# A change to a kernel

A Trainium2 kernel in Tile. Each change is traced through the code before it is run; then its result is given, and at the end why.

## The inputs

From the reference program:

~~~python
D_MODEL = 1024
BATCH = 1
SEQ = 256
DEPTH = 2
N_MIXERS = 2
N_MLA_LAYERS = (DEPTH + 1) // 2
N_SB_LAYERS = DEPTH // 2
BLOCK_Q = 128
EPS = 1e-6
MLA_HEADS = 8
MLA_Q_LORA = 384
MLA_KV_LORA = 256
MLA_NOPE = 128
MLA_ROPE = 64
MLA_V = 128
ROPE_THETA = 10000.0
POS_OFFSET_MAX = 4096
SB_HEADS = 8
SB_HEAD_DIM = D_MODEL // SB_HEADS
MEM_LEN = 256
MEM_HEADS = 4
MEM_HEAD_DIM = 128
D_FF = 4 * D_MODEL
NEG_BIG = -1e30
N_A_LAYERS = DEPTH // 2
N_B_LAYERS = DEPTH - N_A_LAYERS
ALPHA = (2.0 * DEPTH) ** 0.25
BETA = (8.0 * DEPTH) ** -0.25
LN_EPS = 1e-5
NEG_INF = -1e30
RET_HEADS = 4
RET_QK_DIM = D_MODEL // RET_HEADS
RET_V_DIM = 2 * D_MODEL // RET_HEADS
RET_CHUNK = 128
RET_IN = 2 * RET_HEADS * RET_QK_DIM + 2 * RET_HEADS * RET_V_DIM
NSA_HEADS = 16
NSA_GROUPS = 4
NSA_REP = NSA_HEADS // NSA_GROUPS
NSA_HEAD_DIM = D_MODEL // NSA_HEADS
N_BRANCH = 3
CMP_STRIDE = 16
CMP_LEN = 2 * CMP_STRIDE
CMP_HIDDEN = 256
SLC_BLOCK = 64
SLC_TOPK = 16
WINDOW = 512
Q_BLOCK = 128
def setup_inputs(seed=0):
    out = dict(first_inputs(seed))
    for name, value in second_inputs(seed + 1).items():
        if name != "x":
            out[name + "_2"] = value
    return out
def setup_inputs(seed=0):
    import zlib
    import numpy as np
    out = dict(_drawn_inputs(seed))
    spreads = {}
    factors = {'norm_mix': 3.725,
     'norm_cross': 8.0,
     'norm_mem': 7.554,
     'mla_g_q': 8.0,
     'mla_g_kv': 5.909,
     'ada_b_2': 3.32,
     'kv_ada_b_2': 29.213,
     'cmp_pe_2': 8.0,
     'cmp_b1_2': 62.566}
    for name, (base, spread) in spreads.items():
        noise = np.random.default_rng([zlib.crc32(name.encode()), seed]).standard_normal(out[name].shape)
        drawn = base * np.exp(spread * noise) if base else spread * noise
        out[name] = jnp.asarray(drawn.astype(out[name].dtype))
    for name, factor in factors.items():
        out[name] = (out[name] * factor).astype(out[name].dtype)
    return out
~~~

## The kernel

This version passes the check below. Parts that the changes do not touch are left out, as marked.

~~~python
import math
from contextlib import ExitStack
import numpy as np
import concourse.bass as bass
from concourse import mybir
F32 = mybir.dt.float32
F32R = mybir.dt.float32r
F16 = mybir.dt.float16
I32 = mybir.dt.int32
U32 = mybir.dt.uint32
AF = mybir.ActivationFunctionType
ALU = mybir.AluOpType
AX = mybir.AxisListType
PSUM = bass.MemoryType.PSUM
P = 128
S = 256
# ... lines 17 to 22 left out
TWO_PI = 2.0 * math.pi
H_MLA, QL, KVL, ROPE = 8, 384, 256, 64
RET_H, RET_DV = 4, 512
NSA_G, NSA_R, HD, CMP_N = 4, 4, 64, 15
PEER_H, NK, TOPK = 8, 128, 16
PART = 64
GROUP = 4
EARLY = 32
W_SCALE = 1024.0
RAW_BUFS = 4
CONV_BUFS = 4
AHEAD = 4
STAGES = ("mla", "cross0", "mlp0", "sb", "cross1", "mlp1", "final", "ret", "peer0", "nsa", "peer1")
def _tiles(w, cols):
    k = w.shape[0] // P
    out = []
    for c in cols:
        t = w[:, c].reshape(k, P, P)
        out.append(t)
    return np.concatenate(out, axis=0)
def _grans(blocks):
    n, p, c = blocks.shape
    per = 1024 // c
# ... lines 46 to 49 left out
def _pack_t(w, cols=None, group=0):
    if cols is None:
        cols = [slice(i * P, (i + 1) * P) for i in range(w.shape[1] // P)]
    t = _tiles(w, cols)
    if group:
        k = w.shape[0] // P
# ... lines 56 to 58 left out
def _pack_v(w, width=512):
    k, n = w.shape[0] // P, w.shape[1] // width
# ... lines 61 to 64 left out
def _consts():
# ... lines 66 to 77 left out
    ok = (np.arange(CMP_N) * 16 + 31)[None, None, :] <= t[:, :, None]
    parts["cneg"] = np.where(ok, 0.0, NEG).transpose(1, 0, 2).reshape(P, 2 * CMP_N)
    parts["cok"] = ok.astype(f).transpose(1, 0, 2).reshape(P, 2 * CMP_N)
    cols, arrs, at = {}, [], 0
    for n, a in parts.items():
        cols[n] = (at, at + a.shape[1])
        at += a.shape[1]
        arrs.append(np.asarray(a, dtype=f))
    return np.ascontiguousarray(np.concatenate(arrs, axis=1)), cols
def _ret_tables():
# ... lines 88 to 90 left out
    ang = np.arange(S, dtype=f)[:, None] * theta[None, :]
    cos = np.cos(ang.astype(np.float64)).T
    sin = np.sin(ang.astype(np.float64)).T
# ... lines 94 to 105 left out
def _rope_cols():
    f = np.float32
    inv = (f(10000.0) ** (-np.arange(0, ROPE, 2, dtype=f) / f(ROPE))).astype(f)
    ph = np.zeros(P)
    ph[:64] = 0.5 * math.pi
    ph[64:96] = math.pi
    return np.stack([np.tile(inv, 4), ph, ph / TWO_PI], axis=1).astype(f)
def _vectors(a):
    parts = [
# ... lines 115 to 120 left out
        ("cmp_pe", a["cmp_pe_2"].reshape(2, 16, 2, HD).transpose(2, 3, 0, 1).reshape(P, 32)),
# ... lines 122 to 124 left out
    for n, v in parts:
        VEC[n] = (at, at + v.shape[1])
        at += v.shape[1]
    return np.ascontiguousarray(np.concatenate([v for _, v in parts], axis=1))
def pack(a):
# ... lines 130 to 132 left out
    o["pos"] = np.ascontiguousarray(np.broadcast_to(a["positions"], (P, S)))
    o["crow"] = np.ascontiguousarray(np.broadcast_to(a["c_2"], (P, D)))
    o["vec"] = _vectors(a)
    o["consts"] = _consts()[0]
# ... lines 137 to 177 left out
    hcol = lambda g, r: np.arange((g * NSA_R + r) * HD, (g * NSA_R + r + 1) * HD)
# ... lines 179 to 183 left out
    w1 = a["cmp_w1_2"].reshape(2, 16, 2, HD, 256)
    o["cmp_w1"] = np.ascontiguousarray(w1.transpose(0, 2, 3, 1, 4).reshape(2, P, 16 * 256))
    w2 = a["cmp_w2_2"].reshape(2, 2, P, HD)
# ... lines 187 to 265 left out
class TileSum:
    def __init__(self, k, ps, n, start=True):
        self.k, self.ps, self.n, self.start = k, ps, n, start
    def square(self, i, src):
        sq = self.k.act.tile([P, S], F32, name="sq", bufs=2)
        self.k.nc.scalar.activation(sq, src, AF.Square)
        self.add(i, sq)
    def add(self, i, x):
# ... lines 274 to 277 left out
        elif i < self.n - 1:
# ... lines 279 to 281 left out
            k.nc.gpsimd.tensor_tensor(self.acc, prev, x, op=ALU.add)
# ... lines 283 to 286 left out
            k.later(lambda: mm(self.ps, k.ones, x, start=False, stop=True, skip_group_check=True))
class Kern:
    def __init__(self, tc, aps, ctx):
# ... lines 290 to 295 stand in the diff
        for g in list(self.bg):
            try:
                next(g)
# ... lines 299 to 324 left out
    def c(self, name):
        a, b = self.ccols[name]
        return self.const[:, a:b]
# ... lines 328 to 333 left out
        mm(ps, wh, xh, start=start, stop=False)
        mm(ps, wh, xl, start=False, stop=False)
        mm(ps, wl, xh, start=False, stop=stop)
    def lin_head(self, name, xh, xl, kt, evac, psum, tag, pre=None, look=5, hook=None):
        banks = []
# ... lines 339 to 380 left out
    def lin_v(self, name, xh, xl, kt, cg, evac):
        mm = self.nc.tensor.matmul
        self.run_posts()
        for g in range(cg):
            pt = []
            for b in range(2):
                ps = self.ps.tile([P, 512], F32, name="lin")
                pt.append(ps)
            d = self.due()
            for i in range(kt):
                wh, wl = self.ws.block(name, 512)
                for b in range(2):
                    t = slice(b * P, (b + 1) * P)
                    mm(pt[b], xh[:, i, t], wh, start=i == 0, stop=False)
                    mm(pt[b], xl[:, i, t], wh, start=False, stop=False)
                    mm(pt[b], xh[:, i, t], wl, start=False, stop=i == kt - 1)
            for f in d:
                f()
            for b in range(2):
                evac(g, b, pt[b])
    def split(self, h, l, src, scale=None):
        vec = self.nc.vector
        self.run_posts()
        if scale is None:
# ... lines 405 to 409 left out
    def rstd(self, ps, n, eps, pool, name, width=S, out=None):
        nc = self.nc
        v = pool.tile([P, width], F32, name="meanc", bufs=1)
        nc.vector.tensor_scalar(v, ps, 1.0 / n, eps, op0=ALU.mult, op1=ALU.add)
        return self.rstd_of(v, pool, name, width, out)
    def rstd_of(self, v, pool, name, width=S, out=None):
# ... lines 416 to 423 left out
        nc.vector.scalar_tensor_tensor(r, t, 1.5, y, op0=ALU.add, op1=ALU.mult)
        return r
    def setup(self):
        nc, ctx, tc = self.nc, self.ctx, self.tc
        cp = ctx.enter_context(tc.tile_pool(name="const", bufs=1))
# ... lines 429 to 432 left out
        self.const = cp.tile([P, arr.shape[1]], F32, name="consts")
        self.vec = cp.tile([P, self.a["vec"].shape[1]], F32, name="vecs")
# ... lines 435 to 439 left out
    def early_load(self, u):
# ... lines 441 to 443 left out
            x(0, 2)
        elif u == 1:
# ... lines 446 to 458 stand in the diff
    def rope_table(self, room):
        nc = self.nc
# ... lines 461 to 485 stand in the diff
    def silu_c(self):
        nc = self.nc
# ... lines 488 to 490 left out
        yield
        yield
        nc.scalar.activation(e, self.crow, AF.Exp, scale=-1.0)
        yield
        nc.scalar.activation(e, e, AF.Ln, bias=1.0)
        yield
        nc.scalar.activation(e, e, AF.Exp, scale=-1.0)
        nc.vector.tensor_tensor(self.crow, self.crow, e, op=ALU.mult)
    def ada_gen(self):
        nc, pool = self.nc, self.adap
        yield from self.silu_c()
        yield
        crow = self.crow
        tiles = {}
        for j in range(112 + 2):
# ... lines 506 to 509 left out
            if j >= 2:
                t = tiles.pop(j - 2)
                nc.vector.tensor_tensor_reduce(out=t, in0=t, in1=crow, scale=1.0, scalar=0.0,
                                               op0=ALU.mult, op1=ALU.add, accum_out=self.mod[:, j - 2:j - 1])
            yield
            if j % 4:
                yield
        a, b = VEC["ada_b"][0], VEC["kv_ada_b"][1]
        nc.vector.tensor_tensor(self.mod, self.mod, self.vec[:, a:b], op=ALU.add)
        for c0 in (8, 32, 48 + 8, 48 + 32, 96 + 8):
            nc.vector.tensor_scalar(self.mod[:, c0:c0 + 8], self.mod[:, c0:c0 + 8], 1.0, None, op0=ALU.add)
    def norm_begin(self, gname, gi, kts=KT, tag="x", pool=None, bank="sum"):
        st = {}
        pool = pool or self.act
# ... lines 524 to 530 stand in the diff
    def norm_tile(self, st, n, src):
        st["sum"].square(n, src)
        if st["g"]:
            self.split(st["h"][:, n, :], st["l"][:, n, :], src, self.v(st["g"], st["gi"] + n))
    def norm_finish(self, st, n, name, out=None, flush=True):
# ... lines 536 to 538 left out
    def resid(self, name, oh, ol, kt, nxt, scale=None, pre=None):
        nc = self.nc
        def evac(n, ps):
            x = self.X[:, n, :]
            if scale is None:
                nc.vector.tensor_tensor(x, ps, x, op=ALU.add)
            else:
                t = self.act.tile([P, S], F32, name="modt", bufs=2)
                nc.vector.tensor_tensor(t, ps, scale, op=ALU.mult)
                nc.vector.tensor_tensor(x, t, x, op=ALU.add)
            if nxt is not None:
# ... lines 550 to 553 left out
    def late(self, st, n, name, flush=True):
# ... lines 555 to 560 left out
    def soft_causal(self, ps, scale, pool, sb=3):
# ... lines 562 to 566 left out
        for i, sl in enumerate((slice(0, P), slice(P, 384))):
            nc.vector.tensor_tensor_reduce(out=s[:, sl], in0=ps[:, sl], in1=cm[:, sl], scale=1.0, scalar=-3e38,
                                           op0=ALU.add, op1=ALU.max, accum_out=mx[:, i:i + 1])
# ... lines 570 to 574 left out
    def soft_norm(self, s, sm, gate=None):
# ... lines 576 to 578 left out
        if gate is not None:
            nc.vector.tensor_tensor(sm, sm, gate, op=ALU.mult)
        for i, sl in enumerate((slice(0, P), slice(P, 384))):
            nc.vector.tensor_scalar(s[:, sl], s[:, sl], sm[:, i:i + 1], None, op0=ALU.mult)
# ... lines 583 to 589 stand in the diff
        nc.scalar.copy(r, pt[:, :n * P])
# ... lines 591 to 597 stand in the diff
        o = self.out_bank()
        mm(o, v0, pT[:, 0:256], start=True, stop=False)
        mm(o[:, P:], v1, pT[:, 256:384], start=False, stop=True)
        return o
    class Pipe:
# ... lines 603 to 627 left out
        def gen(self):
            while self.q:
                self.run()
# ... lines 631 to 637 stand in the diff
            cq = self.norm_begin("g_q", 0, 3, "cq", mp)
            ckv = self.norm_begin("g_kv", 0, 2, "ckv", mp, bank="o")
            krot = mp.tile([P, S], F32, name="krot")
# ... lines 641 to 646 left out
            def evac(n, p):
                if n < 3:
                    self.norm_tile(cq, n, p)
                elif n < 5:
# ... lines 651 to 655 left out
            def lat_norms(n):
                if n == 4:
# ... lines 658 to 664 left out
                        nc.vector.scalar_tensor_tensor(v[:, j, :], st["ps"], 1.0 / m, r2, op0=ALU.mult, op1=ALU.mult)
                    nc.vector.tensor_scalar(v, v, EPS, None, op0=ALU.add)
# ... lines 667 to 673 left out
            def pre(i):
                self.norm_tile(st, i, self.X[:, i, :])
            self.lin_head("mla_dkv", st["h"], st["l"], KT, evac, self.ps, "lin", pre=pre)
# ... lines 677 to 683 stand in the diff
                if g == 1 and b == 0:
                    self.cols(self.mem_r, self.mem_col)
                nc.scalar.activation(V[:, b, g * 512:(g + 1) * 512], p, AF.Copy, scale=rkcol[:, b:b + 1])
# ... lines 687 to 691 left out
            scale = (P + ROPE) ** -0.5
            oh = mp.tile([P, KT, S], F32R, name="oh")
            ol = mp.tile([P, KT, S], F32R, name="ol")
# ... lines 695 to 701 stand in the diff
                return self.soft_causal(p, scale, mp)
            def tr(h, s):
                return self.transp(s, 3, mp)
            def out(h, pT):
                c = slice(h * P, (h + 1) * P)
                o = self.pv(pT, V[:, 0, c], V[:, 1, c])
                self.split(oh[:, h, :], ol[:, h, :], o)
# ... lines 709 to 728 left out
    def mem_load(self):
        self.memn = self.mempool.tile([P, KT, S], F32, name="memn")
        self.nc.sync.dma_start(self.memn, self.a["memT"])
    def mem_k(self, i, hook=None):
        nc = self.nc
        mp = self.mempool
        mk = self.memkv.tile([P, 4, S], F32, name="memk", bufs=2)
        if i == 0:
            st = self.norm_begin("norm_mem", 0, pool=mp, tag="m", bank="s")
# ... lines 738 to 750 left out
        if self.mem_r is None:
            self.mem_r = self.norm_finish(st, D, "memr", self.mempool)
            self.mem_col = self.mempool.tile([P, 2], F32, name="memcol")
# ... lines 754 to 760 stand in the diff
    def mem_v(self, i):
        mv = self.memkv.tile([P, 2, 512], F32, name="memv", bufs=2)
        self.mv = getattr(self, "mv", []) + [mv]
# ... lines 764 to 766 left out
    def cross(self, i):
        nc, tc = self.nc, self.tc
        st = self.nxt
        rs = self.late(st, D, "rs")
        mm = nc.tensor.matmul
        scale = P ** -0.5
        with tc.tile_pool(name="cross", bufs=1, reuse_waits="tile") as mp:
# ... lines 774 to 780 stand in the diff
                sm = mp.tile([P, 2], F32, name="sm", bufs=5)
                s = mp.tile([P, 2, S], F32, name="ss", bufs=3)
                nc.vector.tensor_reduce(mx, p.rearrange("p (b k) -> p b k", b=2), axis=AX.X, op=ALU.max)
# ... lines 784 to 788 left out
            def norm(s, sm):
                nc.vector.reciprocal(sm, sm)
                for b in range(2):
# ... lines 792 to 798 stand in the diff
                                            s[:, b, m * P:(m + 1) * P], self.ident)
                r = mp.tile([P, 512], F32, name="pT", bufs=2)
                nc.scalar.copy(r, pt)
                return r
            def out(h, pT):
                o = self.out_bank()
                for m in range(2):
                    mm(o, self.mv[i][:, m, h * P:(h + 1) * P], pT[:, m * S:(m + 1) * S], start=m == 0, stop=m == 1)
                self.split(oh[:, h, :], ol[:, h, :], o)
# ... lines 808 to 824 left out
        st = self.nxt
# ... lines 826 to 846 left out
    def sb(self):
        nc, tc = self.nc, self.tc
        st = self.nxt
# ... lines 850 to 852 left out
        with tc.tile_pool(name="sb", bufs=1, reuse_waits="tile") as mp:
# ... lines 854 to 860 left out
                nc.scalar.activation(V[:, b, g * 512:(g + 1) * 512], p, AF.Copy, scale=rcol[:, b:b + 1])
            self.lin_v("sb_v", st["h"], st["l"], KT, 2, evac_v)
            oh = mp.tile([P, KT, S], F32R, name="oh")
# ... lines 864 to 870 stand in the diff
                e = mp.tile([P, 384], F32, name="e", bufs=2)
                sp = mp.tile([P, 384], F32, name="sp", bufs=3)
# ... lines 873 to 876 left out
                nc.vector.scalar_tensor_tensor(sp, z, 0.0, e, op0=ALU.max, op1=ALU.add)
                for c0 in (0, 256):
                    nc.gpsimd.affine_select(sp[:, c0:c0 + P], sp[:, c0:c0 + P], pattern=[[1, P]],
                                            compare_op=ALU.is_gt, fill=0.0, base=0, channel_multiplier=-1)
# ... lines 881 to 887 stand in the diff
                mm(p[:, 256:384], tril, sp[:, 256:384], start=True, stop=True)
                return z, p
# ... lines 890 to 896 left out
            def out(h, a):
                c = slice(h * P, (h + 1) * P)
# ... lines 899 to 905 stand in the diff
                    t = mp.tile([P, S], F32, name=f"qk{j}", bufs=2)
                    dst.append(t)
# ... lines 908 to 916 left out
    def modulate(self, h, l, src, sc, sh, n, eng=None):
        t = self.act.tile([P, S], F32, name="modt", bufs=2)
        (eng or self.nc.vector).tensor_scalar(t, src, self.modcol(sc, n), self.modcol(sh, n), op0=ALU.mult, op1=ALU.add)
# ... lines 920 to 922 left out
        st = self.nxt
# ... lines 924 to 937 left out
    def ret(self):
# ... lines 939 to 941 left out
        with tc.tile_pool(name="ret", bufs=1, reuse_waits="tile") as mp:
# ... lines 943 to 953 left out
                nc.vector.tensor_scalar(m, m, 1.0 / RET_DV, None, op0=ALU.mult)
                nc.vector.tensor_scalar(v, v, m, None, op0=ALU.subtract)
# ... lines 956 to 962 stand in the diff
                    mm(p[:, 256:384], k[:, j, P:], q[:, j, P:], start=j == 0, stop=j == 1)
                a = mp.tile([P, 384], F32, name="a", bufs=2)
# ... lines 965 to 971 stand in the diff
                    sq = self.act.tile([P, S], F32, name="sq", bufs=2)
                    nc.scalar.activation(sq, o, AF.Square)
                    nc.vector.tensor_copy(on[:, h * 4 + d, :], o)
                    mm(pss, self.ones, sq, start=d == 0, stop=d == 3)
                return pss
            def norm(h, pss):
                r = self.rstd(pss, RET_DV, LN_EPS, self.act, "rs")
# ... lines 979 to 982 left out
            for h in range(RET_H):
# ... lines 984 to 986 left out
                def evac(n, p):
# ... lines 988 to 999 left out
                    nc.vector.tensor_tensor(dst[:, 1, :], dst[:, 1, :], t2, op=ALU.add)
# ... lines 1001 to 1014 left out
    def ln_cols(self):
# ... lines 1016 to 1021 left out
        for j, (c, sc, sh) in enumerate(((0, 32, 24), (1, 104, 96), (1, 56, 48), (2, 80, 72))):
# ... lines 1023 to 1026 left out
            nc.vector.tensor_tensor(t[:, 2 * j + 1, :], t[:, 2 * j + 1, :], self.mod[:, sh:sh + KT], op=ALU.add)
# ... lines 1028 to 1035 left out
    def ln_in(self, n, ps, layer, which):
        x = self.X[:, n, :]
        self.nc.vector.scalar_tensor_tensor(x, ps, self.modcol(layer * 48 + which * 24 + 16, n), x,
                                            op0=ALU.mult, op1=ALU.add)
        self.ln_s.add(n, x)
        self.ln_q.square(n, x)
    def ln_stats(self):
# ... lines 1043 to 1048 left out
            nc.gpsimd.tensor_tensor(self.X[:, n, :], self.X[:, n, :], mean, op=ALU.subtract)
        nc.vector.tensor_tensor(m2, mean, mean, op=ALU.mult)
        nc.vector.scalar_tensor_tensor(m2, self.ln_ps[:, 1, :], 1.0 / D, m2, op0=ALU.mult, op1=ALU.subtract)
# ... lines 1052 to 1058 stand in the diff
    def ln_tile(self, n):
        x = self.X[:, n, :]
        self.nc.vector.tensor_tensor(x, x, self.ln_r, op=ALU.mult)
    def ln_map(self, n, h, l, ab):
# ... lines 1063 to 1067 left out
        nc.vector.tensor_scalar(t, x, a, b, op0=ALU.mult, op1=ALU.add)
        nc.vector.tensor_tensor(l[:, n, :], t, h[:, n, :].bitcast(F32), op=ALU.subtract)
    def ln_x(self, n, c):
        x = self.X[:, n, :]
        i = c * KT + n
        self.nc.gpsimd.tensor_scalar(x, x, self.lnx[:, 0, i:i + 1], self.lnx[:, 1, i:i + 1], op0=ALU.mult, op1=ALU.add)
    def ln_store(self, c, store):
        nc = self.nc
        for n in range(KT):
# ... lines 1077 to 1080 left out
            else:
                nc.vector.tensor_scalar(x, x, self.v("ln_g", c * KT + n), self.v("ln_b", c * KT + n),
                                        op0=ALU.mult, op1=ALU.add)
            store(n)
    def peer(self, layer):
# ... lines 1086 to 1095 left out
        self.ps_es.close()
# ... lines 1097 to 1103 left out
        pw = es.enter_context(tc.tile_pool(name="pw", bufs=2, space=PSUM, reuse_waits="tile"))
# ... lines 1105 to 1143 left out
        def tile2(shape, dt, name):
            r = []
            for b in range(2):
                t = tp.tile(shape, dt, name=f"{name}{b}", bufs=1)
                r.append(t)
            return r
        def route():
            done = 0
            while done < 32:
# ... lines 1153 to 1156 left out
                yield
# ... lines 1158 to 1161 left out
            for b in range(2):
                s2 = sv[b].rearrange("p (h c) k -> p h c k", c=2)
                nc.gpsimd.tensor_tensor(comb[b], s2[:, :, 0, :].unsqueeze(3).to_broadcast([P, 8, TOPK, TOPK]),
                                        s2[:, :, 1, :].unsqueeze(2).to_broadcast([P, 8, TOPK, TOPK]), op=ALU.add)
                nc.vector.tensor_copy(sif[b], si[b])
            yield
            yield
            for b in range(2):
                for h in range(8):
                    top16(cv[b][:, h, :], ci[b][:, h, :], comb[b][:, h, :, :].rearrange("p a b -> p (a b)"))
                    yield
# ... lines 1173 to 1178 left out
            for j in range(2):
                for b in range(2):
# ... lines 1181 to 1190 left out
                    yield
                yield
                for b in range(2):
                    nc.vector.tensor_reduce(ix[j][b], ohf[b], axis=AX.X, op=ALU.add)
                    yield
# ... lines 1196 to 1199 left out
            yield
            for b in range(2):
                nc.scalar.activation(w[b], w[b], AF.Exp)
            yield
            for b in range(2):
                nc.vector.tensor_reduce(sm[b], w[b], axis=AX.X, op=ALU.add)
                nc.vector.reciprocal(sm[b], sm[b])
                nc.vector.tensor_tensor(w[b], w[b], sm[b].unsqueeze(2).to_broadcast([P, 8, TOPK]), op=ALU.mult)
            yield
            yield
            pt = []
            for b in range(2):
                t = pw.tile([P, 512], F32, name="w")
                pt.append(t)
                for i, src in enumerate((ix[0][b], ix[1][b], w[b].rearrange("p h k -> p (h k)"))):
                    nc.tensor.transpose(t[:, i * P:(i + 1) * P], src, self.ident)
            yield
            for b in range(2):
                cols = slice(b * P, (b + 1) * P)
                t = pt[b]
# ... lines 1220 to 1225 left out
            yield
# ... lines 1227 to 1231 left out
        def u_chunks(c0, c1, dst, per=None):
# ... lines 1233 to 1242 left out
        def w_gen(part, segs, ab):
            TB = 8
# ... lines 1245 to 1257 left out
            def product(i):
                A, B = live.pop(i)
                pt = pw.tile([P, TB, PART], F32, name="w")
                for t in range(TB):
                    for j in range(2):
                        mm(pt[:, t, :], A[:, :, t], B[:, j, :, t], start=j == 0, stop=j == 1)
                live[i] = pt
# ... lines 1265 to 1269 left out
            for i in range(n + 2):
# ... lines 1271 to 1276 left out
                yield
# ... lines 1278 to 1326 left out
        ps = pw.tile([P, 2, S], F32, name="w")
# ... lines 1328 to 1332 left out
    def nsa(self):
        nc, tc = self.nc, self.tc
        mm = nc.tensor.matmul
        with ExitStack() as es:
# ... lines 1337 to 1354 left out
            for c in range(2):
                z = mp.tile([P, NSA_G, CMP_N, 16], F32, name=f"Z{c}")
# ... lines 1357 to 1359 left out
            vp = mp.tile([P, 2, 2, NSA_G, P], F32, name="vp")
            nc.gpsimd.memset(vp, 0.0)
            hid = mp.tile([P, 2, 2, NSA_G, CMP_N], F32, name="hid")
            kc = mp.tile([P, 2, 2, CMP_N], F32, name="kc")
            nc.gpsimd.memset(kc, 0.0)
            vc = mp.tile([CMP_N, NSA_G, P], F32, name="vc")
# ... lines 1366 to 1368 left out
            def windows(src, lo, par):
                base = src[lo:lo + 64, par:par + 1]
                return bass.AP(tensor=base.tensor, offset=base.offset, ap=[list(base.ap[0]), [16, CMP_N], [2, 16]])
            def zbuild(c, p, swapped):
                for e in range(2):
                    for par in range(2):
# ... lines 1375 to 1377 left out
                        nc.vector.tensor_tensor(Z[c][lo:lo + 64, 2 * p + e], windows(src, lo, par),
                                                pe.unsqueeze(1).to_broadcast([64, CMP_N, 16]), op=ALU.add)
            def evac_k(n, p):
# ... lines 1381 to 1387 stand in the diff
                else:
                    for e in range(2):
# ... lines 1390 to 1393 left out
            def evac_v(g, b, p):
                pr = p.rearrange("p (b g f) -> p b g f", b=2, g=NSA_G)
# ... lines 1396 to 1405 left out
                    mm(pg[:, b, :48], h1[1][:, i, t], wh[:, :48], start=False, stop=False, **kw)
                    mm(pg[:, b, :48], h1[0][:, i, t], wl[:, :48], start=False, stop=i == KT - 1, **kw)
# ... lines 1408 to 1425 stand in the diff
            self.logexp()
            oh = mp.tile([P, KT, S], F32R, name="kh")
# ... lines 1428 to 1430 left out
            def gate(j, e, br):
                h = (2 * (j // 4) + e) * NSA_R + j % 4
# ... lines 1433 to 1439 stand in the diff
                s = mp.tile([P, 2, 2, CMP_N], F32, name="cs", bufs=3)
                mx = mp.tile([P, 4], F32, name="cmx", bufs=2)
                sf = s.rearrange("p e b n -> p (e b) n")
                for e in range(2):
                    nc.vector.tensor_tensor(s[:, e], ps[:, e, :, :CMP_N], cneg, op=ALU.add)
                nc.vector.tensor_reduce(mx, sf, axis=AX.X, op=ALU.max)
                nc.vector.tensor_tensor(sf, sf, mx.unsqueeze(2).to_broadcast([P, 4, CMP_N]), op=ALU.subtract)
# ... lines 1447 to 1449 left out
                nc.vector.tensor_reduce(mx, sf, axis=AX.X, op=ALU.add)
# ... lines 1451 to 1453 left out
                    nc.vector.tensor_tensor(mx[:, 2 * e:2 * e + 2], mx[:, 2 * e:2 * e + 2], gate(j, e, 0), op=ALU.mult)
                nc.vector.tensor_tensor(sf, sf, mx.unsqueeze(2).to_broadcast([P, 4, CMP_N]), op=ALU.mult)
# ... lines 1456 to 1469 stand in the diff
                pT = mp.tile([CMP_N, 512], F32, name="pcT", bufs=3)
                nc.scalar.copy(pT, pt)
                return pT
# ... lines 1473 to 1485 left out
            def s0(it, _):
                kind, j, q, e, br = it
                if kind == "c":
                    return cmp_soft(j, q)
                return dense_soft(j, e, br, q)
            def sn(it, x):
                kind, j, q, e, br = it
                return x if kind == "c" else self.soft_norm(*x, gate=gate(j, e, 1 + br))
            def s1(it, x):
                kind, j, q, e, br = it
                return cmp_tr(x) if kind == "c" else self.transp(x, 3, mp, tb=4)
            def s2(it, x):
                kind, j, q, e, br = it
                if kind == "c":
# ... lines 1500 to 1503 left out
            def evac_q(n, p):
                q = mp.tile([P, S], F32, name="q", bufs=3)
                nc.scalar.activation(q, p, AF.Copy, scale=HD ** -0.5)
# ... lines 1507 to 1516 left out
def plan_of(stages, a):
    def wt(name):
        return name, [a[name][g] for g in range(a[name].shape[0])]
# ... lines 1520 to 1528 left out
    per = {
        "mla": [wt("mla_dkv"), wt("xa_k0"), wt("mla_v"), wt("mla_heads"), wt("xa_v0"), wt("mla_o")],
        "cross0": [wt("xa_q0"), wt("xa_k1"), wt("xa_v1"), wt("xa_o0")],
        "mlp0": [wt("mlp_in0"), wt("mlp_out0")],
        "sb": [wt("sb_v"), wt("sb_qk"), wt("sb_o")],
        "cross1": [wt("xa_q1"), wt("xa_o1")],
# ... lines 1535 to 1542 left out
def body(tc, aps, out, stages=STAGES):
    nc = tc.nc
    with ExitStack() as ctx:
# ... lines 1546 to 1550 left out
        k.ps_es = k.open_ps()
        b1 = ExitStack()
        k.memkv = b1.enter_context(tc.tile_pool(name="memkv", bufs=1))
        k.adap = b1.enter_context(tc.tile_pool(name="ada", bufs=1))
# ... lines 1555 to 1560 stand in the diff
            k.logexp()
            k.bg.append(k.ada_gen())
        for s in stages:
            if s == "mla":
                k.mla()
            elif s == "sb":
# ... lines 1567 to 1572 left out
            elif s[:5] == "cross":
                k.cross(int(s[5]))
                mem.close()
            elif s[:3] == "mlp":
                k.mlp(int(s[3]))
            elif s == "final":
# ... lines 1579 to 1582 left out
            elif s == "ret":
# ... lines 1584 to 1589 left out
                    for n in range(KT):
                        k.modulate(k.h1[0][:, n, :], k.h1[1][:, n, :], k.X[:, n, :], 8, 0, n)
                    k.scale_x()
# ... lines 1593 to 1599 stand in the diff
        store = lambda n: nc.sync.dma_start(out[:, n, :], k.X[:, n, :])
        norms = {"ret": 0, "peer0": 1, "nsa": 2, "peer1": 3}
        if last in norms:
# ... lines 1603 to 1611 left out
        k.ps_es.close()
def kernel(**inputs):
# ... lines 1614 to 1618 left out
    aps = {n: nc.dram_tensor("in_" + n, v.shape, mybir.dt.from_np(v.dtype), kind="ExternalInput").ap()
           for n, v in arrays.items()}
    out = nc.dram_tensor("out", (P, KT, S), F32, kind="ExternalOutput").ap()
# ... lines 1622 to 1626 left out
~~~

## The check

Each version is built for the chip and then run in the instruction-level simulator with its race detector on. The run must end, and the outputs must be finite and agree with the reference within bounds. A version can fail by a data race, a semaphore race, a deadlock, NaN or inf, wrong values, a read of memory that it has not written, or a refusal by the build. The simulator fills memory that was never written with NaN and refuses most reads of bytes that still belong to an earlier tile. Tile gives a tile its slot at its first write; tiles of one tag take their slots in the order in which the code first writes them, while other ready work may be reordered; a deadlock over slots is found when the kernel is built. The race detector takes semaphore waits and drains, with what follows from them, as order. Queue order serves between TensorE's matmuls and transposes, except in the row-tile case below; on another engine it does not order a compute instruction's write after an earlier compute instruction's read, whatever the distance. It also counts as data races, when nothing orders them, two engines on one PSUM bank and 32-partition quadrant, reads included; two matmuls from different row tiles of one tiling mode into one bank and quadrant; and two Pool instructions in which different Q7 cores both read or both write the same 16 partitions, the cores being counted from each operand's start partition. A wait on an engine's compute instruction covers its earlier compute instructions. Most reads of SBUF or PSUM bytes last written under another tensor's name are refused, padding included.

## Change 1, to the kernel above

~~~diff
--- before.py
+++ after.py
@@ -290,6 +290,7 @@
         self.tc, self.nc, self.a, self.ctx = tc, tc.nc, aps, ctx
         self.defer = []
         self.posts = []
+        self.pos = None
         self.bg = []
         self.pool_share = 4
     def tick(self):
@@ -446,13 +447,22 @@
             x(2, 4)
             x(4, 6)
             x(6, 8)
+        elif u == 3 and self.pos is not None:
+            self.nc.sync.dma_start(self.pos, self.a["pos"])
         elif u == 3:
             self.nc.sync.dma_start(self.const, self.a["consts"])
     def iota_table(self):
         nc, cp = self.nc, self.cp
         self.iota8 = cp.tile([P, P, 8], F16, name="iota8")
         nc.vector.tensor_copy(self.iota8, self.c("iota").unsqueeze(2).to_broadcast([P, P, 8]))
-    def open_ps(self):
+    def bank(self, kind, shape):
+        if self.turns and kind != "sum":
+            t = self.ps.tile(shape, F32, name="a", bufs=4)
+        else:
+            t = self.ps.tile(shape, F32, name=kind, bufs=2 if kind == "s" else 1)
+        return t
+    def open_ps(self, turns=True):
+        self.turns = turns
         es = ExitStack()
         self.ps = es.enter_context(self.tc.tile_pool(name="ps", bufs=3, space=PSUM, reuse_waits="tile"))
         return es
@@ -461,25 +471,27 @@
         self.cs = self.mempool.tile([P, S], F32, name="cs")
         inv, ph, pht = (self.v("rope", i) for i in range(3))
         ang, t = room[:, 0:S], room[:, S:2 * S]
-        pos = room[:, 2 * S:3 * S].bitcast(I32)
-        nc.sync.dma_start(pos, self.a["pos"])
-        yield
-        nc.vector.tensor_copy(ang, pos)
-        nc.vector.tensor_scalar(ang, ang, inv, None, op0=ALU.mult)
-        yield
-        nc.vector.tensor_scalar(t, ang, 1.0 / TWO_PI, pht, op0=ALU.mult, op1=ALU.add)
-        nc.vector.tensor_scalar(t, t, 12582912.0, None, op0=ALU.add)
-        yield
-        nc.vector.tensor_scalar(t, t, -12582912.0, None, op0=ALU.add)
+        pos = self.pos
+        v = nc.vector
         c1 = 6.28125
         rest = TWO_PI - c1
         c2 = float(np.float32(round(rest * 2 ** 21) / 2 ** 21))
         c3 = rest - c2
+        yield
+        nc.sync.dma_start(self.const, self.a["consts"])
+        yield
+        self.mem_load()
+        v.tensor_copy(ang, pos)
+        v.tensor_scalar(ang, ang, inv, None, op0=ALU.mult)
+        v.tensor_scalar(t, ang, 1.0 / TWO_PI, pht, op0=ALU.mult, op1=ALU.add)
+        v.tensor_scalar(t, t, 12582912.0, None, op0=ALU.add)
+        yield
+        v.tensor_scalar(t, t, -12582912.0, None, op0=ALU.add)
         for cst in (c1, c2, c3):
-            nc.vector.scalar_tensor_tensor(ang, t, -cst, ang, op0=ALU.mult, op1=ALU.add)
-            yield
-        nc.vector.tensor_scalar(ang, ang, ph, None, op0=ALU.add)
-        nc.vector.tensor_scalar(ang, ang, 3.1415925, -3.1415925, op0=ALU.min, op1=ALU.max)
+            v.scalar_tensor_tensor(ang, t, -cst, ang, op0=ALU.mult, op1=ALU.add)
+        yield
+        v.tensor_scalar(ang, ang, ph, None, op0=ALU.add)
+        v.tensor_scalar(ang, ang, 3.1415925, -3.1415925, op0=ALU.min, op1=ALU.max)
         yield
         nc.scalar.activation(self.cs, ang, AF.Sin)
         self.logexp()
@@ -524,7 +536,7 @@
         if gname:
             st["h"] = pool.tile([P, kts, S], F32R, name=tag + "h", bufs=1)
             st["l"] = pool.tile([P, kts, S], F32R, name=tag + "l", bufs=1)
-        st["ps"] = self.ps.tile([P, S], F32, name=bank, bufs={"sum": 1, "o": 1, "s": 2}[bank])
+        st["ps"] = self.bank(bank, [P, S])
         st["g"], st["gi"], st["kts"] = gname, gi, kts
         st["sum"] = TileSum(self, st["ps"], kts)
         return st
@@ -583,7 +595,7 @@
         return s
     def transp(self, s, n, pool, name="pT", tb=2):
         nc = self.nc
-        pt = self.ps.tile([P, 512], F32, name="t", bufs=1)
+        pt = self.bank("t", [P, 512])
         for i in range(n):
             nc.tensor.transpose(pt[:, i * P:(i + 1) * P], s[:, i * P:(i + 1) * P], self.ident)
         r = pool.tile([P, n * P], F32, name=name, bufs=tb)
@@ -591,7 +603,7 @@
         return r
     def out_bank(self):
         self.run_posts()
-        o = self.ps.tile([P, S], F32, name="o", bufs=1)
+        o = self.bank("o", [P, S])
         return o
     def pv(self, pT, v0, v1):
         mm = self.nc.tensor.matmul
@@ -631,7 +643,6 @@
                 yield
     def mla(self):
         nc, tc, ps = self.nc, self.tc, self.ps
-        self.mem_load()
         st = self.norm_begin("norm_mix", 0, bank="s")
         rs = self.late(st, D, "rs", flush=False)
         with tc.tile_pool(name="mla", bufs=1, reuse_waits="tile") as mp:
@@ -677,7 +688,7 @@
             self.lin_t("mla_dkv", st["h"], st["l"], KT, 6, evac, first=GROUP)
             def evac_v(g, b, p):
                 if g == 0 and b == 0:
-                    pk = self.ps.tile([P, S], F32, name="o", bufs=1)
+                    pk = self.bank("o", [P, S])
                     nc.tensor.matmul(pk, self.c("dup"), kpe, start=True, stop=True)
                     nc.scalar.copy(krot, pk)
                     self.cols(rr["k"], rkcol)
@@ -695,7 +706,7 @@
             mm = nc.tensor.matmul
             def scores(h, qk):
                 qn, qp, kn = qk
-                p = self.ps.tile([P, 512], F32, name="s", bufs=2)
+                p = self.bank("s", [P, 512])
                 for qs, sl, ks in ((slice(0, P), slice(0, P), slice(0, P)), (slice(P, S), slice(P, 384), slice(0, S))):
                     mm(p[:, sl], qn[:, qs], kn[:, ks], start=True, stop=False)
                     mm(p[:, sl], qp[:, qs], krot[:, ks], start=False, stop=True)
@@ -754,7 +765,7 @@
         for n in range(4):
             nc.gpsimd.tensor_tensor(mk[:, n, :], mk[:, n, :], self.mem_r, op=ALU.mult)
     def cols(self, r, dst):
-        pt = self.ps.tile([P, 512], F32, name="t", bufs=1)
+        pt = self.bank("t", [P, 512])
         for j in range(2):
             self.nc.tensor.transpose(pt[:, j * P:(j + 1) * P], r[:, j * P:(j + 1) * P], self.ident)
         self.nc.vector.tensor_copy(dst, pt.rearrange("p (j k) -> p j k", k=P)[:, :2, 0])
@@ -774,7 +785,7 @@
             oh = mp.tile([P, 4, S], F32R, name="coh")
             ol = mp.tile([P, 4, S], F32R, name="col")
             def scores(h, q):
-                p = self.ps.tile([P, 512], F32, name="s", bufs=2)
+                p = self.bank("s", [P, 512])
                 for b in range(2):
                     mm(p[:, b * S:(b + 1) * S], q[:, b * P:(b + 1) * P], self.mk[i][:, h, :], start=True, stop=True)
                 mx = mp.tile([P, 2], F32, name="mx", bufs=5)
@@ -792,7 +803,7 @@
                     nc.vector.tensor_scalar(s[:, b, :], s[:, b, :], sm[:, b:b + 1], None, op0=ALU.mult)
                 return s
             def tr(h, s):
-                pt = self.ps.tile([P, 512], F32, name="t", bufs=1)
+                pt = self.bank("t", [P, 512])
                 for m in range(2):
                     for b in range(2):
                         nc.tensor.transpose(pt[:, m * S + b * P:m * S + (b + 1) * P],
@@ -864,7 +875,7 @@
             ol = mp.tile([P, KT, S], F32R, name="ol")
             def scores(h, qk):
                 q, k = qk
-                p = self.ps.tile([P, 512], F32, name="s", bufs=2)
+                p = self.bank("s", [P, 512])
                 mm(p[:, 0:256], k[:, 0:P], q, start=True, stop=True)
                 mm(p[:, 256:384], k[:, P:], q[:, P:], start=True, stop=True)
                 z = mp.tile([P, 384], F32, name="z", bufs=4)
@@ -881,7 +892,7 @@
                 return z, sp
             def sums(h, zs):
                 z, sp = zs
-                p = self.ps.tile([P, 512], F32, name="t", bufs=1)
+                p = self.bank("t", [P, 512])
                 tril = self.c("tril")
                 mm(p[:, 0:256], tril, sp[:, 0:256], start=True, stop=False)
                 mm(p[:, P:256], self.ones, sp[:, 256:384], start=False, stop=True)
@@ -899,7 +910,7 @@
                 o = self.pv(a, V[:, 0, c], V[:, 1, c])
                 self.split(oh[:, h, :], ol[:, h, :], o)
             pipe = self.Pipe([lambda h, _: scores(*h), lambda h, s: sums(h, s), lambda h, t: weights(*t),
-                              lambda h, t: out(h[0], t)], (2, 1, 1))
+                              lambda h, t: out(h[0], t)], (2, 1, 2))
             for h in range(8):
                 dst = []
                 for j in range(2):
@@ -956,7 +967,7 @@
             self.lin_v("ret_v", xh, xl, KT, 4, evac_v)
             def scores(h, qk):
                 q, k = qk
-                p = self.ps.tile([P, 512], F32, name="s", bufs=2)
+                p = self.bank("s", [P, 512])
                 for j in range(2):
                     mm(p[:, 0:256], k[:, j, 0:P], q[:, j, :], start=j == 0, stop=j == 1)
                 for j in range(2):
@@ -965,7 +976,7 @@
                 nc.vector.tensor_tensor(a, p[:, :384], tab[:, 512 + h * 384:512 + (h + 1) * 384], op=ALU.mult)
                 return a
             def out(h, a):
-                pss = self.ps.tile([P, S], F32, name="sum", bufs=1)
+                pss = self.bank("sum", [P, S])
                 for d in range(4):
                     c = slice(h * 512 + d * P, h * 512 + (d + 1) * P)
                     o = self.pv(a, V[:, 0, c], V[:, 1, c])
@@ -1052,7 +1063,7 @@
         nc.vector.tensor_scalar(m2, m2, 0.0, LN_EPS, op0=ALU.max, op1=ALU.add)
         self.ln_r = self.rstd_of(m2, self.act, "rs")
     def ln_resid(self, name, yh, yl, kt, layer, which):
-        ps = self.ps.tile([P, 2, S], F32, name="sum", bufs=1)
+        ps = self.bank("sum", [P, 2, S])
         self.ln_begin(ps)
         self.lin_t(name, yh, yl, kt, KT, lambda n, p: self.ln_in(n, p, layer, which))
         self.ln_stats()
@@ -1381,7 +1392,7 @@
                 if n < 4:
                     nc.scalar.copy(nat[:, n, :], p)
                     def sw(n=n):
-                        t = self.ps.tile([P, S], F32, name="o", bufs=1)
+                        t = self.bank("o", [P, S])
                         mm(t, self.c("swap"), nat[:, n, :], start=True, stop=True)
                         zbuild(n // 2, n % 2, t)
                     self.later(sw)
@@ -1408,18 +1419,18 @@
             nc.scalar.activation(gates, pg[:, :, :48], AF.Sigmoid)
             for c in range(2):
                 for ht in range(2):
-                    p = self.ps.tile([P, NSA_G * CMP_N], F32, name="s", bufs=2)
+                    p = self.bank("s", [P, NSA_G * CMP_N])
                     for l in range(16):
                         mm(p, w1[:, c, l, ht * P:(ht + 1) * P], Z[c][:, :, :, l], start=l == 0, stop=l == 15)
                     nc.scalar.activation(hid[:, c, ht].rearrange("p g n -> p (g n)"), p, AF.Gelu_apprx_tanh,
                                          bias=self.v("cmp_b1", c * 2 + ht))
-            p = self.ps.tile([P, NSA_G, CMP_N], F32, name="s", bufs=2)
+            p = self.bank("s", [P, NSA_G, CMP_N])
             for ht in range(2):
                 mm(p, w2[:, ht, :P], hid[:, 0, ht], start=ht == 0, stop=ht == 1)
             for e in range(2):
                 nc.vector.tensor_copy(kc[e * 64:(e + 1) * 64, :, e, :], p[e * 64:(e + 1) * 64, e::2, :])
             for g in range(NSA_G):
-                p = self.ps.tile([CMP_N, HD], F32, name="s", bufs=2)
+                p = self.bank("s", [CMP_N, HD])
                 for ht in range(2):
                     mm(p, hid[:, 1, ht, g, :], w2[:, ht, P:], start=ht == 0, stop=ht == 1)
                 nc.vector.tensor_copy(vc[:, g, (g % 2) * 64:(g % 2 + 1) * 64], p)
@@ -1433,7 +1444,7 @@
                 return gates[:, :, h * 3 + br]
             def cmp_soft(j, q):
                 p = j // 4
-                ps = self.ps.tile([P, 2, 2, 16], F32, name="s", bufs=2)
+                ps = self.bank("s", [P, 2, 2, 16])
                 for e in range(2):
                     for b in range(2):
                         mm(ps[:, e, b, :CMP_N], q[:, b * P:(b + 1) * P], kc[:, p, e, :], start=True, stop=True)
@@ -1456,14 +1467,14 @@
                 return s
             def dense_soft(j, e, br, q):
                 p = j // 4
-                ps = self.ps.tile([P, 512], F32, name="s", bufs=2)
+                ps = self.bank("s", [P, 512])
                 k = kT[:, br, p, e, :]
                 mm(ps[:, 0:P], q[:, 0:P], k[:, 0:P], start=True, stop=True)
                 mm(ps[:, P:384], q[:, P:], k, start=True, stop=True)
                 return self.soft_causal(ps, 1.0, mp, sb=5)
             acc = {}
             def cmp_tr(s):
-                pt = self.ps.tile([CMP_N, 512], F32, name="t", bufs=1)
+                pt = self.bank("t", [CMP_N, 512])
                 for e in range(2):
                     for b in range(2):
                         nc.tensor.transpose(pt[:, e * S + b * P:e * S + (b + 1) * P], s[:, e, b, :], self.ident)
@@ -1555,6 +1566,7 @@
         mem = ExitStack()
         if "mla" in stages:
             k.mempool = mem.enter_context(tc.tile_pool(name="mem", bufs=1))
+            k.pos = k.mempool.tile([P, S], I32, name="pos")
         k.ws.start()
         if "mla" not in stages:
             k.iota_table()
@@ -1593,7 +1605,7 @@
                 k.ret()
             elif s[:4] == "peer":
                 k.peer(int(s[4]))
-                k.ps_es = k.open_ps()
+                k.ps_es = k.open_ps(turns=False)
             elif s == "nsa":
                 k.nsa()
         last = stages[-1]
~~~

### Trace

1. The diff in order.
- `__init__` sets `self.pos = None`.
- `early_load(3)` loads `self.pos` when it exists, else `self.const`.
- New `bank(kind, shape)`: PSUM tag "a" with four slots, or the old tags. `open_ps(turns=True)` records the mode.
- `rope_table` reads `self.pos`, issues the consts DMA and `mem_load`, and regroups its yields.
- `norm_begin`, `transp`, `out_bank`, `cols` and the stage bodies take PSUM tiles through `bank`.
- `mla` loses its `mem_load` call.
- The sb pipe's delays go from `(2, 1, 1)` to `(2, 1, 2)`.
- `body` makes `k.pos`, an I32 tile [P, S] in `mempool`, and reopens PSUM after a peer with `turns=False`.

2. Bank total. The old tags are "lin" 3, "s" 2, "t" 1, "o" 1 and "sum" 1, which is 8 banks. With turns they become "lin" 3, "a" 4 and "sum" 1, again 8. The Trainium skill gives 8 banks of 2 KiB per partition. The largest shapes passed, [P, 512] and [P, 2, S] in F32, are 2048 bytes, one bank each. An old tag left in an unseen line before the first peer would make a ninth bank, but none is printed. After `open_ps(turns=False)`, `bank` returns the old counts: 2 for "s" and 1 for the rest.

3. Is `self.turns` set before the first `bank`? `k.ps_es = k.open_ps()` precedes the stage loop, and `self.turns = turns` is the first statement of `open_ps`. `norm_begin` and `cols` run later. After `peer`, the mode and the pool change together. This closes.

4. Can the shared tag "a" lock in mla? The long holders are `st` (`bank="s"`), `ckv` (`bank="o"`) and, after them, mem_k's norm (`bank="s"`); `cq` stays on "sum". Even with all three live, one slot remains. A score tile is read by `soft_causal` before that call returns. A transpose tile is copied inside `transp`, and the `o` tile is given to `split` in the same `out`, which posts its Vector read for the next `run_posts`. Each turn therefore likely ends before its slot is needed again. By the time the heads run, the input norm and latent norms have been consumed. No cycle shows.

5. Can it lock in sb? `sums` returns `p`, which `weights` reads one pipe step later. Before the change "t" had one slot. The passing kernel could write sums(h+1) only after weights(h), so the pipe must run later stages first. In a middle trip after the change, the live PSUM tiles are at most p(h), one score tile and one output tile: at most three of four "a" slots. The mem norm is already finished. This closes for PSUM.

6. Does the longer delay lock an SBUF tag? With later stages first, sp(h) is read two trips after it is written, so at most two copies are needed and three exist. If `weights` only reads z, z(h) lives for three trips: at most three are needed and `bufs=4` stands. The result of `weights` now waits two trips instead of one, so two slots suffice.

7. Step 6 depends on whether `weights` writes into z. If it does, z(h) lives for five trips. If a head entered on each trip, the fifth z, written at trip h+4, would then wait for out(h), which comes a trip later: a slot cycle. The body of `weights` is left out, so neither its output tile nor its slot count can be settled. sp carries at least one slot more than its life needs, and z at 4 carries at least one spare too when `weights` has its own output. That fits a separate tile with a spare, but it is no proof. The printed lines do not show a cycle.

8. First and last trips in sb. Head 0 goes through scores at trip 0, sums at 2, weights at 3 and out at 5. Head 7 reaches out five trips after its scores, when no more heads enter. `pipe.pre`, given to the `sb_o` linear, runs the pipe while a head up to its index is queued, so the longer tail still empties. `oh` and `ol` are full eight-head tiles and V lives for the whole pool, so their operands persist.

9. Position data. Who writes `pos` before the read? `k.pos` is made before `k.ws.start()`, and `early_load(3)` then takes the branch `self.pos is not None`. It writes all [P, S] int32 under that name. `v.tensor_copy(ang, pos)` reads the same tile, as an I32 to F32 conversion on the Vector engine. The old bitcast scratch is gone. The tile adds 1024 bytes per partition; the pool total cannot be formed.

10. Is `const` read before it is loaded? The consts DMA now sits after the generator's first yield, so it is traced on the second `next`. In mla two of the printed readers are `self.c("dup")`, in `evac_v` after the whole of `lin_head` and `lin_t`, and `cols` with `self.ident`, in the same callback. The inverse frequencies come from `vec`, not `const`. Whether `ones` is a view of `const` or its own tile stands in left-out setup lines. Its first use is deferred from the next to last add of `TileSum`, some way into `lin_head`, which leaves the generator a few turns. No earlier read is printed. Later readers such as `tril` follow.

11. `mem_load` moves behind the second yield. It writes `memn` whole, and the readers are in `mem_k`. The generator formerly had more yields than it now has, so it ends sooner. `rope_table` already took `cs` from the same `mempool`, which stays open until after cross.

12. Rope arithmetic. The order is still angle, scaled multiple, plus 12582912, minus 12582912, three reductions by c1, c2 and c3, phase, clamp, Sin. Rounding by two separate instructions is kept. All operands are SBUF F32 apart from `pos`. Removing yields only brings dependent Vector instructions closer, and Tile draws semaphores for those dependences. The Trainium skill warns that neighbouring Vector instructions are not safe without such a wait.

13. PSUM contents under one name. `transp` reads `:n * P`, which it wrote. `cols` reads element 0 of two written blocks. `cmp_soft` reads `:CMP_N`. `soft_causal`'s printed reads end at column 384. No new column is read, so a slot that earlier held another shape exposes nothing. Each first matmul keeps `start=True`, which by the Trainium skill clears the has_written bits of the bank and quadrants written. Tiles live together never share a bank, so a start in one tile cannot clear another tile's bits.

14. ret and nsa. ret's `pss` is "sum" in both modes; its score and four `o` tiles are short turns. In nsa `turns` is false, so `bank` gives exactly the old tags, and the deferred `sw` gets "o" with one slot as before.

15. Weighing. The riskiest printed point is the sb delay: perhaps a slot deadlock if `weights` works inside z, met at build time. Next is the postponed consts load. The first is countered by z's `bufs=4`, enough when `weights` only reads z, and the second by the placement of `self.c("dup")` and `cols` after both linears. The bank sum stays at 8 and every new operand has a writer under its own name. The forecast is a pass, with a slot deadlock as the main alternative.

Verdict before the run: it passes the check (chance of passing: 64 in 100).

### Result

The version passed the check.

## Why change 1 passed

A near version was refused by the build:

~~~text
ValueError: Not enough space for pool "ps" with 18 kb per partition, max_allocated=0 in MemoryType.PSUM. There was 8 banks left
  Pool allocated at kernel.py:461
  line 1629, in kernel: body(tc, aps, out)
  line 1550, in body: with ExitStack() as ctx:
~~~

From that version to this one (the hunks that bear on the fault; 13 others are left out):

~~~diff
--- before.py
+++ after.py
@@ -33,5 +33,4 @@
 CONV_BUFS = 4
 AHEAD = 4
-O_BUFS = 2
 STAGES = ("mla", "cross0", "mlp0", "sb", "cross1", "mlp1", "final", "ret", "peer0", "nsa", "peer1")
 def _tiles(w, cols):
@@ -457,5 +456,12 @@
         self.iota8 = cp.tile([P, P, 8], F16, name="iota8")
         nc.vector.tensor_copy(self.iota8, self.c("iota").unsqueeze(2).to_broadcast([P, P, 8]))
-    def open_ps(self):
+    def bank(self, kind, shape):
+        if self.turns and kind != "sum":
+            t = self.ps.tile(shape, F32, name="a", bufs=4)
+        else:
+            t = self.ps.tile(shape, F32, name=kind, bufs=2 if kind == "s" else 1)
+        return t
+    def open_ps(self, turns=True):
+        self.turns = turns
         es = ExitStack()
         self.ps = es.enter_context(self.tc.tile_pool(name="ps", bufs=3, space=PSUM, reuse_waits="tile"))
@@ -531,5 +537,5 @@
             st["h"] = pool.tile([P, kts, S], F32R, name=tag + "h", bufs=1)
             st["l"] = pool.tile([P, kts, S], F32R, name=tag + "l", bufs=1)
-        st["ps"] = self.ps.tile([P, S], F32, name=bank, bufs={"sum": 1, "o": O_BUFS, "s": 2}[bank])
+        st["ps"] = self.bank(bank, [P, S])
         st["g"], st["gi"], st["kts"] = gname, gi, kts
         st["sum"] = TileSum(self, st["ps"], kts)
@@ -590,5 +596,5 @@
     def transp(self, s, n, pool, name="pT", tb=2):
         nc = self.nc
-        pt = self.ps.tile([P, 512], F32, name="t", bufs=1)
+        pt = self.bank("t", [P, 512])
         for i in range(n):
             nc.tensor.transpose(pt[:, i * P:(i + 1) * P], s[:, i * P:(i + 1) * P], self.ident)
@@ -598,5 +604,5 @@
     def out_bank(self):
         self.run_posts()
-        o = self.ps.tile([P, S], F32, name="o", bufs=O_BUFS)
+        o = self.bank("o", [P, S])
         return o
     def pv(self, pT, v0, v1):
@@ -683,5 +689,5 @@
             def evac_v(g, b, p):
                 if g == 0 and b == 0:
-                    pk = self.ps.tile([P, S], F32, name="o", bufs=O_BUFS)
+                    pk = self.bank("o", [P, S])
                     nc.tensor.matmul(pk, self.c("dup"), kpe, start=True, stop=True)
                     nc.scalar.copy(krot, pk)
@@ -887,5 +893,5 @@
             def sums(h, zs):
                 z, sp = zs
-                p = self.ps.tile([P, 512], F32, name="t", bufs=1)
+                p = self.bank("t", [P, 512])
                 tril = self.c("tril")
                 mm(p[:, 0:256], tril, sp[:, 0:256], start=True, stop=False)
@@ -1387,5 +1393,5 @@
                     nc.scalar.copy(nat[:, n, :], p)
                     def sw(n=n):
-                        t = self.ps.tile([P, S], F32, name="o", bufs=O_BUFS)
+                        t = self.bank("o", [P, S])
                         mm(t, self.c("swap"), nat[:, n, :], start=True, stop=True)
                         zbuild(n // 2, n % 2, t)
@@ -1600,5 +1606,5 @@
             elif s[:4] == "peer":
                 k.peer(int(s[4]))
-                k.ps_es = k.open_ps()
+                k.ps_es = k.open_ps(turns=False)
             elif s == "nsa":
                 k.nsa()
~~~

The bank total of the pool `ps` could most easily have broken. A pool reserves, for each tag, its slot count times its largest tile, and each PSUM tile here is padded to one 2 KiB bank. The PSUM page of the Trainium skill gives 8 banks per partition.

The near version kept the old tags but made "o" `bufs=O_BUFS`, with `O_BUFS = 2`. Its tags come to "lin" 3, "s" 2, "t" 1, "o" 2 and "sum" 1: 9 banks, exactly the message's "18 kb per partition" against "8 banks left".

This version drops `O_BUFS`. With `turns` set, `bank` puts "s", "t" and "o" tiles under `name="a", bufs=4`, so the total is 3 + 4 + 1 = 8. After a peer, `open_ps(turns=False)` gives one slot to "t", "o" and "sum" and two to "s", again 8. The pool is reopened there, so the two tag sets do not add up in one pool.

Fewer separate slots could have locked instead. Apart from the sum tiles that `norm_begin` holds, which step 4 counts, the printed turns are short: `transp` copies its tile out before it returns, and in sb only the tile of `sums` waits a pipe step. The build found no cycle. The near run shows only the space limit; it says nothing about the slot order.

On a chip. No chip run of this version is shown, and a pass in the simulator leaves that open.

The trace in hindsight. The forecast was right. Step 2 decided it: the count of 8 banks in both modes is the sum whose nine-bank variant the build refused, and steps 4 and 5 add that four shared slots suffice for the printed users.

Two inferences go further than the printed code. In step 5 the single "t" slot does not prove that the pipe "must run later stages first", and in step 7 a wait of the fifth z for out(h) is not by itself "a slot cycle". No printed line makes out(h) depend on that z. Recounted: delays `(2, 1, 2)` put out five trips after scores; if a head entered on each trip, head 7 would end at trip 12, and for no write to wait on later code z would need three slots if only read, five if `weights` wrote into it.

Steps 5 to 7 rest on the left-out bodies of `Pipe` and `weights`, and step 10 on unseen setup of `ones`; the spare-slot argument in step 7 is a guess. The pass settles that no slot cycle and no refused read occurs.

To carry over. When PSUM tags of a pool are merged or given more slots, add up slots times banks for every tag in each mode the pool is opened in, against 8 banks, then check that the longest-held tiles leave a slot free in the shared tag.
